# A change to a kernel

A Trainium2 kernel in raw Bass. Each change is traced through the code before it is run; then its result is given, and at the end why.

## The inputs

From the reference program:

~~~python
D_MODEL = 1024
BATCH = 1
SEQ = 512
DEPTH = 2
N_META = 16
BLOCK_Q = 128
MIX_WIDTH = D_MODEL // 2
V_HEAD_DIM = 64
MLA_HEADS = MIX_WIDTH // V_HEAD_DIM
QK_NOPE_DIM = 64
QK_ROPE_DIM = 32
QK_HEAD_DIM = QK_NOPE_DIM + QK_ROPE_DIM
Q_LORA_RANK = 3 * D_MODEL // 8
KV_LORA_RANK = D_MODEL // 4
ROPE_BASE = 10000.0
CONV_WIDTH = MIX_WIDTH
CONV_K = 3
S5_WIDTH = MIX_WIDTH
S5_GROUP = 16
S5_GROUPS = S5_WIDTH // S5_GROUP
S5_STATE = 64
N_BRANCH = 3
D_FF = 128 * ((8 * D_MODEL // 3 + 127) // 128)
ALPHA = (2.0 * DEPTH) ** 0.25
BETA = (8.0 * DEPTH) ** -0.25
LN_EPS = 1e-5
RMS_EPS = 1e-6
IN_SPLITS = (Q_LORA_RANK, KV_LORA_RANK, QK_ROPE_DIM, CONV_WIDTH, CONV_WIDTH, CONV_WIDTH, S5_WIDTH, N_BRANCH * D_MODEL)
D_IN = sum(IN_SPLITS)
kernel_name = "hybrid_mla_shortconv_s5_deepnorm_macaron"
~~~

The reference program's inputs, by name, type and shape:

~~~text
x: float32 [1, 512, 1024]
meta: float32 [16, 1024]
ffn1_w_gate: float32 [2, 1024, 2816]
ffn1_w_up: float32 [2, 1024, 2816]
ffn1_w_down: float32 [2, 2816, 1024]
ln1_g: float32 [2, 1024]
ln1_b: float32 [2, 1024]
w_in: float32 [2, 1024, 5792]
mla_q_norm_g: float32 [2, 384]
mla_w_uq: float32 [2, 384, 768]
mla_kv_norm_g: float32 [2, 256]
mla_w_ukv: float32 [2, 256, 1024]
mla_w_o: float32 [2, 512, 1024]
conv_w: float32 [2, 3, 512]
conv_b: float32 [2, 512]
conv_w_out: float32 [2, 512, 1024]
s5_a_re: float32 [2, 32, 64]
s5_a_im: float32 [2, 32, 64]
s5_log_dt: float32 [2, 32]
s5_b_re: float32 [2, 32, 64, 16]
s5_b_im: float32 [2, 32, 64, 16]
s5_c_re: float32 [2, 32, 16, 64]
s5_c_im: float32 [2, 32, 16, 64]
s5_d: float32 [2, 32, 16]
s5_w_glu: float32 [2, 512, 512]
s5_b_glu: float32 [2, 512]
s5_w_out: float32 [2, 512, 1024]
w_o: float32 [2, 1024, 1024]
ln2_g: float32 [2, 1024]
ln2_b: float32 [2, 1024]
ffn2_w_gate: float32 [2, 1024, 2816]
ffn2_w_up: float32 [2, 1024, 2816]
ffn2_w_down: float32 [2, 2816, 1024]
ln3_g: float32 [2, 1024]
ln3_b: float32 [2, 1024]
~~~

## The kernel

This version passes the check below. Parts that the changes do not touch are left out, as marked.

~~~python
import numpy as np
import concourse.bass as bass
from concourse import mybir
from contextlib import ExitStack
P = 128
D_MODEL, SEQ, DEPTH, N_META = 1024, 512, 2, 16
L = SEQ + N_META
HALF = L // 2
TB = 3
SUM_AT = 272
MIX = D_MODEL // 2
HEADS, NOPE, ROPE, VDIM = 8, 64, 32, 64
# ... lines 13 to 19 left out
KD, NF, MT = D_MODEL // P, D_FF // P, MIX // P
TC = 8
NC = L // TC
# ... lines 23 to 73 left out
PC_GB, PC_D = 69, 73
PC_N = 77
# ... lines 76 to 81 left out
class Span:
    def __init__(self, first, blocks):
        self.half, self.blocks = (L - first) // 2, blocks
        self.tok = self.half // blocks
        self.all = slice(first, L)
        self.halves = [slice(first, first + self.half), slice(first + self.half, L)]
# ... lines 88 to 96 left out
    def done(self, ins):
        ins.then_inc(self.sem, 1)
        self.n += 1
        self.wait()
# ... lines 101 to 113 left out
def build(nc, t):
# ... lines 115 to 118 left out
    with ctx:
        UNIT = L * 4
        base = (nc.sbuf_base + 31) // 32 * 32
        ctx.enter_context(nc.sbuf_tensor("arena", [P, ARENA_WORDS], f32))
# ... lines 123 to 140 left out
        U = lambda k: m0 + k * UNIT
# ... lines 142 to 147 left out
        par, _ = new("par", [P, PC_N])
# ... lines 149 to 161 left out
        cl_at = end(TC * 2 * 512)
# ... lines 163 to 167 left out
        cl = at("s5_out", [P, TC, 2, 512], f32, cl_at)
        lfS = at("s5_in_states", [P, 2, PAIRS, GROUP, TC], f32, end(2 * PAIRS * GROUP * TC))
# ... lines 170 to 172 left out
        ug = at("s5_u", [P, TC, MT, NC], f32, U(0))
# ... lines 174 to 186 left out
        back = at("s5_back", [P, 4, HALF], f32, U(10))
        K = at("s5_toeplitz", [P, MT, TC, P], f32, lfT_at)
        yh = at("s5_y_hi", [P, MT, L], f32r, U(41))
        yl = at("s5_y_lo", [P, MT, L], f32r, U(45))
# ... lines 191 to 208 left out
        ghf, yhf, ohf, shf, mhf = (v.bitcast(f32) for v in (gh, yh, oh, sh, mh))
        kvh3, kvl3 = (v[:, 0:2 * L].rearrange("p (k t) -> p k t", k=2) for v in (kvh, kvl))
        ps = ctx.enter_context(nc.psum_tensor("ps", [P, 8, 512], f32))
        pair = lambda k, sp=EVERY: ps[:, 2 * k:2 * k + 2, 0:sp.half]
        two = lambda ap: ap.rearrange("p (h t) -> p h t", h=2)
        HALVES = [slice(0, HALF), slice(HALF, L)]
        def sem(name):
            return ctx.enter_context(nc.semaphore(name))
# ... lines 217 to 226 left out
        dve_step, passed = sem("dve_step"), sem("passed")
# ... lines 228 to 242 left out
        k_zero, k_ready, k_taken, y_ready, y_taken, gelu_done, yh_done, y_split = (
            sem("k_zero"), sem("k_ready"), sem("k_taken"), sem("y_ready"), sem("y_taken"), sem("gelu_done"),
            sem("yh_done"), sem("y_split"))
# ... lines 246 to 342 left out
        def _(pool):
# ... lines 344 to 356 left out
            def root(l, which, h):
                sp = norm_span(l * 3 + which)
                pool.wait_ge(ln_var, (l * 3 + which) * 2 + (h + 1))
                v = tok_root[0:sp.tok, h, 0:sp.blocks]
                pool.tensor_tensor(v, v, minus_half[0:sp.tok, :].to_broadcast([sp.tok, sp.blocks]),
# ... lines 362 to 393 left out
        def _(pe):
# ... lines 395 to 458 left out
            def layer_norm_sums(n, h):
                pe.wait_ge(ln_sums, n * 3 + (h + 3))
                sp = norm_span(n)
                for src, bank in ((stat[:, 1], 4 + h), (stat[:, 2], 6 + h)):
                    for j in range(sp.blocks):
                        t0 = sp.halves[h].start + j * sp.tok
                        ins = nc.tensor.matmul(ps[0:sp.tok, bank, SUM_AT + j:SUM_AT + j + 1], src[:, t0:t0 + sp.tok],
                                               ones[:, 0:1], start=True, stop=True)
                    ins.then_inc(ln_stat, 1)
            def spread(n, h, src, bank):
                sp = norm_span(n)
                for j in range(sp.blocks):
                    ins = nc.tensor.matmul(ps[:, bank, j * sp.tok:(j + 1) * sp.tok],
                                           src[0:sp.tok, h, j:j + 1].to_broadcast([sp.tok, P]), ident[0:sp.tok, 0:sp.tok],
# ... lines 473 to 481 left out
            def last_tiles(l, which, c, hi, lo, nk):
# ... lines 483 to 485 left out
                for h in range(2):
                    for d in range(WHOLE, KD):
# ... lines 488 to 494 left out
                        for p, (w, x) in enumerate(((w_hi, hi), (w_hi, lo), (w_lo, hi))):
# ... lines 496 to 499 left out
                            for k in range(nk):
                                ins = nc.tensor.matmul(ps[:, bank, 0:sp.half], w[:, s, k * P:(k + 1) * P],
# ... lines 502 to 558 left out
            def turn_inputs(l, n):
# ... lines 560 to 564 left out
                for k in range(4):
                    ins = nc.tensor.transpose(ps[:, 4 + n % 4, k * P:(k + 1) * P],
# ... lines 567 to 581 left out
            def s5_states_in(l):
                pe.wait_ge(u_stacked, l * 128 + 128)
                pe.wait_ge(lf_taken, l * 8 + 8)
                for m in range(MT):
                    pe.wait_ge(m1_taken, l * (N_M1 - 1) + (STATES_AT + m + 1))
                    for ri in range(2):
                        for q in range(4):
                            for g in range(2):
                                p = 4 * m + q
                                ins = nc.tensor.matmul(ps[64 * g:64 * g + 64, 2 * m + ri, q * NC:(q + 1) * NC],
# ... lines 592 to 616 left out
            def s5_toeplitz(l):
                pe.wait_ge(cl_ready, l + 1)
                for m in range(MT):
                    for q in range(4):
                        p = 4 * m + q
                        for ri in range(2):
                            ins = nc.tensor.matmul(ps[32 * q:32 * q + 32, 2 + m, 0:TC * 32],
# ... lines 624 to 627 left out
            def s5_outputs(l):
# ... lines 629 to 631 left out
                for m in range(MT):
                    a = 2 * (m % 2)
                    if m >= 2:
                        pe.wait_ge(y_taken, l * MT + (m - 1))
                    for j in range(TC):
                        for bank, (lo, up) in enumerate(((0, 4), (4, 8))):
# ... lines 638 to 640 left out
                            nc.tensor.matmul(ps[:, a + bank, (s0 - lo) * NC:4 * NC], K[:, m, j, :],
                                             ug[:, s0 - j:up - j, m, :], start=j == 0, stop=False,
                                             skip_group_check=True)
                    for s in range(TC):
                        for ri in range(2):
                            for q in range(4):
                                p = 4 * m + q
                                ins = nc.tensor.matmul(
                                    ps[32 * q:32 * q + 32, a + s // 4, (s % 4) * NC:(s % 4 + 1) * NC],
                                    cl[:, s, ri, p * 32:(p + 1) * 32], X[:, ri, p, :],
                                    start=False, stop=ri == 1, skip_group_check=True)
                    ins.then_inc(y_ready, 1)
            def glu(l):
                pe.wait_ge(conv_taken, l * 3 * MT + 3 * MT)
                by_tiles(l, [pair(k) for k in GLU_PAIR], B_GLU, yh, yl, y_split, l * MT, nk=MT,
                         free=[None, None, (y_taken, l * MT + MT - 1), (y_taken, l * MT + MT)])
            def values(l):
                pe.wait_ge(lat_ready, l * 5 + 5)
                for k in range(2):
# ... lines 660 to 662 left out
                    for i in range(NQ):
                        if k == 0 and i % 2 == 0:
                            pe.wait_ge(glu_sig, l * MT + (1, 2, 3)[i // 2])
                        tok = slice(k * L + i * P, k * L + (i + 1) * P)
                        for n, (x, w) in enumerate(((kvh, w_hi), (kvl, w_hi), (kvh, w_lo))):
                            ins = nc.tensor.matmul(ps[:, V_BANK[i], :], x[:, tok], w[:, s, 0:HEADS * VDIM],
# ... lines 669 to 675 left out
            def heads(l):
# ... lines 677 to 699 left out
                def scores(h0, b, j):
# ... lines 701 to 704 left out
                    if j < NQ - 1:
                        ins = nc.tensor.matmul(ps[:, j % 2, 0:q0 + P], qT[0:QKD, b, q0:q0 + nq],
                                               kT[0:QKD, b, 0:q0 + P], start=True, stop=True)
                    else:
                        for h in range(2):
                            ins = nc.tensor.matmul(ps[0:nq, h, 0:HALF], qT[0:QKD, b, q0:q0 + nq],
                                                   kT[0:QKD, b, h * HALF:(h + 1) * HALF], start=True, stop=True)
                    ins.then_inc(s_done, 1)
                def transposes(h0, b, j):
# ... lines 714 to 717 left out
                    for k in range(j + 1):
                        k0, nk = QT[k]
                        if nk == P:
                            ins = nc.tensor.transpose(ps[:, 2 + buf, k * nq:(k + 1) * nq],
                                                      pr[0:nq, buf, k0:k0 + P], ident[0:nq, 0:nq])
                        else:
                            ins = nc.tensor.matmul(ps[0:nk, 2 + buf, k * nq:(k + 1) * nq],
# ... lines 725 to 735 left out
                def values_sum(h0, b, parts=(0, 1)):
                    for k in range(NQ):
                        k0, nk = QT[k]
                        for part in parts:
# ... lines 740 to 744 left out
                            ins = nc.tensor.matmul(
                                ps[64 * part:64 * part + 64, 4 + 2 * b + part, q0 - first:end - first],
# ... lines 747 to 821 left out
            for n in range(WARM):
                nc.tensor.matmul(ps[:, 7, 0:P], ones[:], ones[:], start=True, stop=True)
# ... lines 824 to 838 left out
        def _(act):
# ... lines 840 to 868 left out
            def norm_tile(l, which, k, h):
# ... lines 870 to 873 left out
                if h == 0:
                    ACTV(xh[:, k, sp.halves[0]], ps[:, 1 + 2 * (k % 2), 0:sp.half], ACT.Identity,
                         bias=par[:, col:col + 1]).then_inc(ln_hi, 1)
                    return
                ACTV(z[:, k, sp.halves[1]], z[:, k, sp.halves[1]], ACT.Identity, bias=par[:, col:col + 1]).then_inc(ln_out[1], 1)
# ... lines 879 to 882 left out
            def norm_out(l, which, k):
                col = PC_LN + which * 16 + 8 + k
                sp = norm_span(l * 3 + which)
                if which == 2:
                    act.wait_ge(x_ready[0], (l * 3 + which + 1) * KD + (k + 1))
                    ACTV(z[:, k, sp.halves[0]], ps[:, 1 + 2 * (k % 2), 0:sp.half], ACT.Identity,
                         bias=par[:, col:col + 1]).then_inc(ln_out[0], 1)
# ... lines 890 to 951 left out
            def take_turned(l, n):
                act.wait_ge(lf_turned, l * 8 + (n + 1))
                ACTV(lfT[:, n % 2, 4 * (n // 2):4 * (n // 2) + 4],
                     ps[:, 4 + n % 4, :].rearrange("p (q n) -> p q n", q=4)).then_inc(lf_taken, 1)
            def take_toeplitz(l):
                wait_apart(act, k_zero, l + 1)
                for m in range(MT):
                    act.wait_ge(k_ready, l * MT + (m + 1))
                    for q in range(4):
                        r = slice(32 * q, 32 * q + 32)
                        ACTV(K[r, m, :, r], ps[r, 2 + m, 0:TC * 32].rearrange("p (j o) -> p j o", j=TC)).then_inc(k_taken, 1)
# ... lines 963 to 981 left out
            for l in range(DEPTH):
# ... lines 983 to 985 left out
                act.dma_start(par[:], t["par"][ds(l, 1)].rearrange("a p c -> (a p) c")).then_inc(par_in, 16)
# ... lines 987 to 990 left out
                for n in range(N_M1):
                    c = B_M1 + n
                    if n == MT:
                        wait_apart(act, m1_taken, l * (N_M1 - 1) + (MT + 4))
                        for qg in range(8):
                            act.dma_start(u8[:, qg].rearrange("p m c -> p (m c)"),
                                          ug[GROUP * qg:GROUP * (qg + 1)].rearrange("h s m c -> h s (m c)")
# ... lines 998 to 1006 left out
                    if n < MT:
                        for h in range(2):
                            out = ug[:, :, n, h * HC:(h + 1) * HC]
                            ins = ACTV(out, src[:, h].rearrange("p (c s) -> p s c", s=TC))
# ... lines 1011 to 1021 left out
                for m in range(MT):
                    act.wait_ge(y_taken, l * MT + (m + 1))
                    ACTV(ug[:, :, m], ug[:, :, m], ACT.Gelu_apprx_tanh).then_inc(gelu_done, 1)
# ... lines 1025 to 1028 left out
                for m in range(MT):
# ... lines 1030 to 1033 left out
                    ACTV(two(stat[:, m]), pair(GLU_PAIR[m]), ACT.Sigmoid,
                         bias=par[:, PC_GB + m:PC_GB + m + 1]).then_inc(glu_sig, 1)
                for k in range(2):
                    round_ahead(l, B_V + k)
                for k in range(NQ):
                    act.wait_ge(v_done, l * NQ + (k + 1))
                    ACTV(V[:, k], ps[:, V_BANK[k], :]).then_inc(v_taken, 1)
# ... lines 1041 to 1054 left out
                def exps(i, b, j):
# ... lines 1056 to 1060 left out
                    src, dst = (ps[:, j % 2, 0:q0 + P], pr[:, buf, 0:q0 + P]) if nq == P else (
# ... lines 1062 to 1064 left out
                def copy_t(i, b, j):
# ... lines 1066 to 1068 left out
                    if nq == P:
                        ins = ACTV(PT[:, 0:j + 1, q0:q0 + P],
                                   ps[:, bank, 0:(j + 1) * P].rearrange("p (k q) -> p k q", q=P))
                    else:
                        ACTV(PT[:, 0:j, q0:q0 + nq], ps[:, bank, 0:j * nq].rearrange("p (k q) -> p k q", q=nq))
                        ins = ACTV(PT[0:nq, j, q0:q0 + nq], ps[0:nq, bank, j * nq:(j + 1) * nq])
                    ins.then_inc(pt_done, 1)
                def take_o(i, b):
                    wait_apart(act, pv_done, 2 * (l * HEADS) + i * 4 + 2 * (b + 1))
                    for part in range(2):
                        first, end = PV_AT[part:part + 2]
                        ins = ACTV(olf[64 * b:64 * b + 64, ds(i, 1), first:end].rearrange("p a t -> p (a t)"),
                                   ps[64 * part:64 * part + 64, 4 + 2 * b + part, 0:end - first])
# ... lines 1082 to 1131 left out
        def _(dve):
            tt, ts, stt = nc.vector.tensor_tensor, nc.vector.tensor_scalar, nc.vector.scalar_tensor_tensor
            MUL, ADD, SUB = ALU.mult, ALU.add, ALU.subtract
# ... lines 1135 to 1137 left out
            def split_tile(st, hi, lo, rest, after=None):
                st.done(ts(hi, rest, 1.0, None, MUL))
                return tt(lo, rest, hi.bitcast(f32), SUB)
            def layer_norm(l, which, st, scale, bd):
# ... lines 1142 to 1144 left out
                def take(k):
                    dve.wait_ge(chunk_done, done_at(l, bd + k))
                    ins = stt(two(z[:, k, sp.all]), pair(k % 2, sp), scale, two(z[:, k, sp.all]), MUL, ADD)
                    follow(ins, z_taken, t0 + (k + 3))
                def add_tile(k):
                    st.done(tt(pair(2, sp), pair(2, sp), two(z[:, k, sp.all]), ADD))
                def add_square(k, square):
                    dve.wait_ge(ln_square, n * 12 + square)
                    st.done(tt(pair(3, sp), pair(3, sp), two(stat[:, 3 + k % 2, sp.all]), ADD))
                def take_half(k, h):
# ... lines 1155 to 1159 left out
                    ins = stt(z[:, k, cols], ps[:, HALF_BANK[h][k - WHOLE], 0:sp.half], scale, z[:, k, cols], MUL, ADD)
                    follow(ins, z_half[h], n * 4 + (k - 3) + 4 * h)
                    total = ps[:, 4 + h, 0:sp.half]
                    st.done(tt(total if k < KD - 1 else stat[:, 1, cols], total, z[:, k, cols], ADD))
                def add_half_square(k, h, square):
                    cols, total = sp.halves[h], ps[:, 6 + h, 0:sp.half]
                    dve.wait_ge(ln_square, n * 12 + square)
                    return tt(total if k < KD - 1 else stat[:, 2, cols], total, stat[:, 3 + k % 2, cols], ADD)
                if which == 1:
                    take(0)
                    take(1)
                dve.wait_ge(ln_stat, n * 5 + 3)
                st.done(ts(pair(3, sp), pair(2, sp), 1.0 / (2 * P), None, MUL))
                for k in range(KD):
                    ins = tt(two(z[:, k, sp.all]), two(z[:, k, sp.all]), pair(3, sp), SUB)
                follow(ins, ln_dev, n + 1)
                if which != 1:
                    take(0)
                st.done(ts(pair(2, sp), two(z[:, 0, sp.all]), 1.0, None, MUL))
                if which != 1:
                    take(1)
                add_tile(1)
                for k in (2, 3):
                    take(k)
# ... lines 1184 to 1192 left out
                def tail(h):
                    cols = sp.halves[h]
                    mean, root = ps[:, 4 + h, 0:sp.half], ps[:, 6 + h, 0:sp.half]
                    scaled = lambda k: z[:, k, cols] if h else ps[:, 1 + 2 * (k % 2), 0:sp.half]
                    sums, squares = (ps[0:sp.tok, b + h, SUM_AT:SUM_AT + sp.blocks] for b in (4, 6))
                    m_, v_, t_ = (v[0:sp.tok, h, 0:sp.blocks] for v in (tok_mean, tok_root, tok_tmp))
                    dve.wait_ge(ln_stat, n * 5 + (4 + 2 * h))
                    follow(ts(m_, sums, 1.0 / D_MODEL, None, MUL), ln_mean, n * 2 + (h + 1))
                    st.done(tt(t_, m_, m_, MUL))
                    dve.wait_ge(ln_stat, n * 5 + (5 + 2 * h))
                    st.done(stt(v_, squares, 1.0 / D_MODEL, t_, MUL, SUB))
                    ts(v_, v_, LN_EPS / ALPHA ** 2, None, ADD).then_inc(ln_var, 1)
                    dve.wait_ge(ln_wide, n * 4 + (2 * h + 3))
                    dev = lambda k: tt(z[:, k, cols], z[:, k, cols], mean, SUB)
# ... lines 1207 to 1214 left out
                    for k in range(KD + 1):
                        if k < KD:
# ... lines 1217 to 1221 left out
                            stt(scaled(k), z[:, k, cols], par[:, col:col + 1], root, MUL, MUL).then_inc(ln_scaled, 1)
                        if k + 3 < KD:
                            st.done(dev(k + 3))
                        if k and h == 0:
                            dve.wait_ge(ln_hi, m * KD + k)
                            col = PC_LN + which * 16 + k - 1
                            stt(xl[:, k - 1, cols], scaled(k - 1), par[:, col + 8:col + 9],
                                xhf[:, k - 1, cols], ADD, SUB).then_inc(x_ready[h], 1)
# ... lines 1230 to 1236 left out
            def layer_norm_shift(sp):
                tt(stat[:, 1, sp.all], z[:, 0, sp.all], z[:, 1, sp.all], ADD).then_inc(ln_sums, 1)
            def ffn(l, b0, w, st):
                sp = stream(l) if w else EVERY
                for part, ((f0, nf), at_) in enumerate(zip(PARTS, PART_AT)):
                    bu, bd = b0 + at_, b0 + at_ + 2 * nf
                    t0 = takes_at(l, 2 * w, part)
                    for f in range(nf):
# ... lines 1245 to 1249 left out
                        st.done(ts(gh[:, f, sp.all], glf[:, f, sp.all], 1.0, None, MUL))
                        tt(gl[:, f, sp.all], glf[:, f, sp.all], ghf[:, f, sp.all], SUB).then_inc(hid_done, 1)
                        if w == 0:
                            tables_beside(l, part, f, st)
                        if w == 1 and part == 0:
                            for k in ((f,), (f, f + 2))[f >= 4]:
                                cols = sp.halves[0]
                                tt(z[:, k, cols], xhf[:, k, cols], xlf[:, k, cols], ADD)
# ... lines 1258 to 1261 left out
                    for d in range(KD):
                        dve.wait_ge(chunk_done, done_at(l, bd + d))
                        ins = stt(two(z[:, d, sp.all]), pair(d % 2, sp), 0.5 / ALPHA, two(z[:, d, sp.all]), MUL, ADD)
# ... lines 1265 to 1287 left out
            def s5_angles(l, st):
# ... lines 1289 to 1292 left out
                st.done(ts(q(5), q(4), TWO_PI_INV, ROUND, MUL, ADD))
                st.done(ts(q(5), q(5), ROUND, None, SUB))
                for c in (PI_A, PI_B, PI_C):
                    st.done(stt(q(4), q(5), -c, q(4), MUL, ADD))
                ts(q(4), q(4), SIN_MAX, -SIN_MAX, ALU.min, ALU.max).then_inc(trig_in, 1)
            def s5_turn(l, st):
# ... lines 1299 to 1301 left out
                st.done(ts(q(7), q(7), -2.0, 1.0, MUL, ADD))
# ... lines 1303 to 1305 left out
                for k in range(3):
# ... lines 1307 to 1311 left out
                    tt(re, q(8), q(9), SUB)
                    st.done(ts(im, q(10), 2.0, None, MUL))
                    mag = up
            def s5_coefficients(l, st):
# ... lines 1316 to 1318 left out
                st.done(tt(q(8), q(8), q(9), ADD))
                st.done(ts(q(8), q(8), -0.5, 1.5, MUL, ADD))
# ... lines 1321 to 1324 left out
                st.done(tt(q(5), q(5), q(8), ADD))
                nc.vector.reciprocal(q(5), q(5))
                st.done(ts(q(8), s5lam[:, 0], -1.0, None, ADD))
# ... lines 1328 to 1331 left out
                tt(q(3), q(3), q(4), ADD)
                st.done(tt(q(6), q(6), q(7), SUB))
                tt(s5cf[:, 0], q(3), q(5), MUL)
                tt(s5cf[:, 1], q(6), q(5), MUL)
                st.done(ts(q(11), q(8), 1.0, None, MUL))
                dve.wait_ge(b_in, l * 32 + 32)
            def cmul(st, out, ar, ai, br, bi, n):
# ... lines 1339 to 1345 left out
                tt(out[0], f(p4[0]), f(p4[1]), SUB)
                st.done(tt(out[1], f(p4[2]), f(p4[3]), ADD))
# ... lines 1348 to 1350 left out
            def in_step(l, j, st):
# ... lines 1352 to 1355 left out
                br, bi = own if j == 0 else [lfS[:, n, :, :, TC - j] for n in range(2)]
                cmul(st, [lfS[:, n, :, :, TC - 1 - j] for n in range(2)], each(s5lam[:, 0], GROUP),
                     each(s5lam[:, 1], GROUP), br, bi, GROUP)
                if j == TC - 1:
                    dve.sem_inc(lf_ready, 1)
            def turn_step(l, d, st):
                wr, wi = turns
                if d == 0:
                    dve.memset(wr[:, :, 0:1], 1.0)
                    dve.memset(wi[:, :, 0:1], 0.0)
                    for n in range(2):
                        ins = ts(turns[n][:, :, 1], turn[:, n], 1.0, None, MUL)
# ... lines 1368 to 1374 left out
            def out_step(l, j, st):
                if j == 1:
                    dve.wait_ge(c_in, l * 16 + 16)
                    st.done(ts(cl[:, 0, 1], cl[:, 0, 1], -1.0, None, MUL))
# ... lines 1379 to 1386 left out
                tt(cl[:, j, 0], p4[0], p4[1], ADD)
                st.done(tt(cl[:, j, 1], p4[2], p4[3], SUB))
                if j == TC - 1:
                    dve.sem_inc(cl_ready, 1)
            def conv_tile(l, m, st):
# ... lines 1392 to 1397 left out
                taken(ts(two(stat[:, 0]), there(0), 1.0, None, MUL), 0)
                taken(tt(two(conv_u[:, 2:]), two(stat[:, 0]), there(1), MUL), 1)
                tap = lambda j: par[:, PC_CW + 4 * j + m:PC_CW + 4 * j + m + 1]
                st.done(ts(stat[:, 0], conv_u[:, 2:], tap(2), par[:, PC_CB + m:PC_CB + m + 1], MUL, ADD))
                for j in (1, 0):
                    st.done(stt(stat[:, 0], conv_u[:, j:j + L], tap(j), stat[:, 0], MUL, ADD))
                taken(tt(two(zlf[:, m]), two(stat[:, 0]), there(2), MUL), 2)
                split_tile(st, zh[:, m], zl[:, m], zlf[:, m]).then_inc(conv_done, 1)
            def scan_begin(l, st):
                dve.wait_ge(x_ready[1], l * 24 + 16)
                dve.memset(decays[:, :, 0:1], 0.0)
                ts(decays[:, :, 1:NC], decay[:].unsqueeze(2).to_broadcast([P, PAIRS, NC - 1]), 1.0, None, MUL)
                st.done(dve.memset(X[:, :, :, 0:1].rearrange("p r q c -> p (r q) c"), 0.0))
                N = NC - 1
                t2 = [stat[:, n, 0:4 * N].rearrange("p (q c) -> p q c", q=4) for n in range(2)]
                for m in range(MT):
                    dve.wait_ge(f_ready, l * MT + (m + 1))
                    fr, fi = (ps[:, 2 * m + n, 0:4 * NC].rearrange("p (q c) -> p q c", q=4)[:, :, 0:N] for n in range(2))
                    wr, wi = (v[:, 4 * m:4 * m + 4, 1:NC] for v in turns)
                    gr, gi = (X[:, n, 4 * m:4 * m + 4, 1:NC] for n in range(2))
                    tt(gr, fr, wr, MUL)
                    tt(t2[0], fi, wi, MUL)
                    tt(gi, fi, wr, MUL)
                    follow(tt(t2[1], fr, wi, MUL), f_taken, l * MT + (m + 1))
                    tt(gr, gr, t2[0], ADD)
                    ins = tt(gi, gi, t2[1], SUB)
                    st.done(ins)
            def scan(l, st):
                for n in range(2):
                    y = X[:, n].rearrange("p q c -> p (q c)")
                    ins = nc.vector.tensor_tensor_scan(y, decays[:].rearrange("p q c -> p (q c)"), y, 0.0, MUL, ADD)
                st.done(ins)
            def scan_turned_back(l, m, st):
                a, b, c, d = (back[:, n] for n in range(4))
                wr, wi = (v[:, 4 * m:4 * m + 4].rearrange("p q c -> p (q c)") for v in turns)
                yr, yi = (X[:, n, 4 * m:4 * m + 4].rearrange("p q c -> p (q c)") for n in range(2))
                tt(a, yr, wr, MUL)
                tt(b, yi, wi, MUL)
                tt(c, yr, wi, MUL)
                st.done(tt(d, yi, wr, MUL))
                tt(yr, a, b, SUB)
                ins = tt(yi, c, d, ADD)
                if m < MT - 1:
                    st.done(ins)
                else:
                    follow(ins, scan_done, l + 1)
                    dve.memset(K[:], 0.0).then_inc(k_zero, 1)
            def latent_sums(l, st):
                for n, (src, k1, m0_) in enumerate(((cqf, 3, MT), (kvf, 2, MT + 3))):
                    for k in range(k1):
                        dve.wait_ge(m1_taken, l * (N_M1 - 1) + (m0_ + k + 5))
                        dst = stat[:, 3 + n] if k == 0 else stat[:, 0]
                        ins = tt(dst, src[:, k], src[:, k], MUL)
                        if k:
                            st.done(ins)
                            ins = tt(stat[:, 3 + n], stat[:, 3 + n], stat[:, 0], ADD)
                        if k < k1 - 1:
                            st.done(ins)
                    ins.then_inc(rms_sums, 1)
                dve.wait_ge(chunk_done, done_at(l, B_M1 + N_M1 - 1))
                src = pair((N_M1 - 1) % 4)
                tt(two(kr[64:96]), src[64:96], two(rope_cos[64:96]), MUL)
                follow(tt(two(stat[64:96, 2]), src[96:128], two(rope_sin[96:128]), MUL), kr_taken, l + 1)
                tt(kr[64:96], kr[64:96], stat[64:96, 2], ADD).then_inc(kr_done, 1)
            def latent_stats(l):
                dve.wait_ge(rms_stat, l * 2 + 2)
                for n, width in enumerate((QR, KVR)):
                    ins = ts(two(stat[:, 3 + n]), pair(2 + n), 1.0 / width, RMS_EPS, MUL, ADD)
                ins.then_inc(rms_taken, 1)
            def latents_begin(l, st):
                for v in (kvh, kvl):
                    dve.memset(v[:, 2 * L:2 * L + P].bitcast(f32), 0.0)
                dve.wait_ge(rms_sd, l + 1)
                for n in range(2):
                    ins = nc.vector.reciprocal(stat[:, 3 + n], stat[:, 3 + n])
                st.done(ins)
            def latent_tiles(l, n, st):
                src, hi, lo, k1, col = ((cqf, cqh, cql, 3, PC_QG), (kvf, kvh3, kvl3, 2, PC_KG))[n]
                for k in range(k1):
                    g = par[:, col + k:col + k + 1]
                    st.done(tt(src[:, k], src[:, k], stat[:, 3 + n], MUL))
# ... lines 1479 to 1496 stand in the diff
                    tt(tok(slf[:, m]), gelu, tok(stat[:, m]), MUL).then_inc(glu_out, 1)
            def heads(l, st):
                scale = QKD ** -0.5
                at_head = lambda i, b: l * HEADS + i * 2 + b
                def rope_q(i, b):
                    dve.wait_ge(chunk_done, done_at(l, B_HEAD + 4 * b) + i * 8)
                    src = pair(3 - b)
                    tt(two(qT[64:96, b]), src[64:96], two(rope_cos[64:96]), MUL)
                    follow(tt(two(stat[64:96, 1 + b]), src[96:128], two(rope_sin[96:128]), MUL),
                           q_turned, at_head(i, b) + 1)
                    tt(qT[64:96, b], qT[64:96, b], stat[64:96, 1 + b], ADD).then_inc(q_ready, 1)
                def row_max(i, b, j):
                    q0, nq = QT[j]
                    col = NQ * b + j
                    dve.wait_ge(s_done, at_head(i, b) * NQ + (j + 1))
                    if nq == P:
                        diag, row, ax = ps[:, j % 2, q0:q0 + P], ps[:, j % 2, 0:q0 + P], AX.X
                    else:
                        diag, row, ax = ps[0:nq, 1, q0 - HALF:L - HALF], pair(0)[0:nq], AX.XY
                    st.done(tt(diag, diag, mask[0:nq, 0:nq], ADD))
                    st.done(nc.vector.tensor_reduce(small[0:nq, 0, col:col + 1], row, ax, ALU.max))
                    ts(small[0:nq, 1, col:col + 1], small[0:nq, 0, col:col + 1], -scale, None,
                       MUL).then_inc(nb_ready, 1)
                def normalise(i, b, j):
                    q0, nq = QT[j]
                    col, buf = NQ * b + j, (NQ * b + j) % 2
                    dve.wait_ge(p_exp, at_head(i, b) * NQ + (j + 1))
                    st.done(nc.vector.reciprocal(small[0:nq, 3, col:col + 1], small[0:nq, 2, col:col + 1]))
                    n = q0 + nq
                    ts(pr[0:nq, buf, 0:n], pr[0:nq, buf, 0:n], small[0:nq, 3, col:col + 1], None,
                       MUL).then_inc(p_ready, 1)
                def take_branch(i, b):
                    dve.wait_ge(conv_sig, at_head(i, b) + 1)
                    dve.wait_ge(chunk_done, done_at(l, B_HEAD + 4 * b + 3) + i * 8)
                    sp = stream(l)
                    dst = mlf[:, ds(i * 2 + b, 1), sp.all].rearrange("p a (h t) -> p (a h) t", h=2)
                    stt(dst, two(stat[:, 0, sp.all]), 1.0, pair(3 - b, sp), ADD, MUL).then_inc(conv_mul, 1)
                def head(i, b, i_next, last=False):
                    row_max(i, b, 0)
                    row_max(i, b, 1)
                    normalise(i, b, 0)
                    normalise(i, b, 1)
                    row_max(i, b, 2)
                    row_max(i, b, 3)
                    normalise(i, b, 2)
                    normalise(i, b, 3)
                    row_max(i, b, 4)
                    take_branch(i, b)
                    normalise(i, b, 4)
                    if not last:
                        rope_q(i_next, 1 - b)
                dve.wait_ge(glu_out, l * MT + MT)
                rope_q(0, 0)
                with loop(dve, 0, HEADS // 2 - 1) as i:
                    st.enter(i, 30)
                    head(i, 0, i)
                    head(i, 1, i + 1)
                    st.leave(HEADS // 2 - 1)
                head(HEADS // 2 - 1, 0, HEADS // 2 - 1)
                head(HEADS // 2 - 1, 1, 0, last=True)
            def split_branches(l, st):
                for m in range(MT):
                    st.done(ts(sh[:, m], slf[:, m], 1.0, None, MUL))
                    tt(sl[:, m], slf[:, m], shf[:, m], SUB).then_inc(s_split, 1)
                dve.wait_ge(o_done, l * HEADS + HEADS)
                for m in range(MT):
                    st.done(ts(oh[:, m], olf[:, m], 1.0, None, MUL))
                    tt(ol[:, m], olf[:, m], ohf[:, m], SUB).then_inc(o_split, 1)
            def merge(l, st):
                sp = stream(l)
                with loop(dve, 0, KD // 2) as i:
                    st.enter(i, 6)
                    for b in range(2):
                        k = ds(i * 2 + b, 1)
                        flat = lambda ap: ap[:, k, sp.all].rearrange("p a t -> p (a t)")
                        for r in range(2):
                            n = 2 * b + r
                            dve.wait_ge(gate_sig, l * 2 * KD + i * 4 + (n + 3))
                            dve.wait_ge(chunk_done, done_at(l, B_MERGE + 2 * n + 1) + i * 8)
                            ins = stt(two(stat[:, 2, sp.all]), two(stat[:, n % 2, sp.all]), 1.0,
                                      pair(2 * (n % 2) + 1, sp), ADD, MUL)
                            follow(ins, merge_mul, l * 2 * KD + i * 4 + (n + 3))
                            st.done(tt(flat(mlf), flat(mlf), stat[:, 2, sp.all], ADD))
                        tt(flat(z), flat(xhf), flat(xlf), ADD)
                        st.done(ts(flat(mh), flat(mlf), 1.0, None, MUL))
                        tt(flat(ml), flat(mlf), flat(mhf), SUB).then_inc(mix_done, 1)
# ... lines 1583 to 1593 left out
            for h in range(2):
                for k in range(KD):
# ... lines 1596 to 1599 left out
                    ts(xh[:, k, HALVES[h]], z[:, k, HALVES[h]], 1.0, None, MUL).then_inc(first_hi, 1)
                    dve.wait_ge(first_hi, h * KD + k + 1)
                    tt(xl[:, k, HALVES[h]], z[:, k, HALVES[h]], xhf[:, k, HALVES[h]], SUB).then_inc(x_ready[h], 1)
# ... lines 1603 to 1633 left out
def _layout(inp):
# ... lines 1635 to 1643 left out
    a["par"] = np.ascontiguousarray(np.concatenate(cols, 2))
# ... lines 1645 to 1680 left out
~~~

## The check

Each version is built for the chip and then run in the instruction-level simulator with its race detector on. The run must end, and the outputs must be finite and agree with the reference within bounds. A version can fail by a data race, a semaphore race, a deadlock, NaN or inf, wrong values, a read of memory that it has not written, or a refusal by the build. The simulator fills memory that was never written with NaN and refuses most reads of bytes that still belong to an earlier tile.

## Change 1, to the kernel above

~~~diff
--- before.py
+++ after.py
@@ -1479,18 +1479,25 @@
                     st.done(ts(hi[:, k], src[:, k], g, None, MUL))
                     stt(lo[:, k], src[:, k], g, hi[:, k].bitcast(f32), MUL, SUB).then_inc(lat_ready, 1)
             def s5_outputs(l, st):
-                for m in range(MT):
-                    dve.wait_ge(y_ready, l * MT + (m + 1))
-                    half = lambda ap: ap.rearrange("p (h s) c -> p h s c", h=2)
+                half = lambda ap: ap.rearrange("p (h s) c -> p h s c", h=2)
+                tok = lambda ap: ap.rearrange("p (c s) -> p c s", s=TC)
+                def take(m):
                     stt(half(ug[:, :, m]), half(ug[:, :, m]), par[:, PC_D + m:PC_D + m + 1],
                         ps[:, 2 * (m % 2):2 * (m % 2) + 2, 0:HALF].rearrange("p h (s c) -> p h s c", s=TC // 2),
                         MUL, ADD).then_inc(y_taken, 1)
-                tok = lambda ap: ap.rearrange("p (c s) -> p c s", s=TC)
-                for m in range(MT):
+                def split_gelu(m):
                     dve.wait_ge(gelu_done, l * MT + (m + 1))
                     gelu = ug[:, :, m].rearrange("p s c -> p c s")
                     st.done(ts(tok(yh[:, m]), gelu, 1.0, None, MUL))
                     tt(tok(yl[:, m]), gelu, tok(yhf[:, m]), SUB).then_inc(y_split, 1)
+                for m in range(MT - 1):
+                    dve.wait_ge(y_ready, l * MT + (m + 1))
+                    take(m)
+                dve.wait_ge(y_ready, l * MT + MT)
+                split_gelu(0)
+                take(MT - 1)
+                for m in range(1, MT):
+                    split_gelu(m)
                 for m in range(MT):
                     dve.wait_ge(glu_sig, l * MT + (m + 1))
                     gelu = ug[:, :, m].rearrange("p s c -> p c s")
~~~

### Trace

1. The diff, piece by piece.
   - `half` moves out of its loop, and `tok` moves from between the loops to in front of them. They are pure view makers and touch no buffer.
   - The first loop body becomes `take(m)`: `stt` on `ug[:, :, m]`, `par` and PSUM banks 0-1 or 2-3, incrementing `y_taken`. Its `y_ready` wait moves to the callers.
   - The second loop body becomes `split_gelu(m)`: a wait on `gelu_done`, writes of `yh[:, m]` and `yl[:, m]`, an increment of `y_split`.
   - The new order is take 0, 1, 2, then a wait for `y_ready` at `l * MT + MT`, split 0, take 3, then splits 1, 2, 3. The old order was takes 0-3, then splits 0-3.
   - The `glu_sig` loop after it is context, and it still uses `tok` from the enclosing function.

2. Names and operands. `half` is one lambda used by `take`, and `m` is now a parameter, so no late binding arises. For m = 3 the PSUM slice is `2 * (3 % 2)` = 2, so banks 2 and 3, and `HALF` = 264 = 4 * 66 columns of each. `ug[:, :, 3]` is [128, 8, 66], which `half` makes [128, 2, 4, 66]; the PSUM view is [128, 2, 4, 66] too. There is one PSUM tensor input, one SBUF tensor input and one pointer scalar, and the Trainium skill allows one PSUM tensor input to a VectorE instruction. The output is SBUF. No operand is new, and nothing is allocated.

3. Counts for layer 0 (MT = 4). `y_ready` is waited for at 1, 2, 3 and 4, each once. `y_taken` rises to 1, 2, 3 on takes 0-2 and to 4 on take 3. `gelu_done` is waited for at 1, 2, 3, 4 and `y_split` rises to 4. Layer 1 adds 4 to each. The number of `st.done` calls is the same, one per split; `done` increments its semaphore, bumps `n` and waits on the spot, so a different place in the stream leaves its counting whole.

4. Can the new order deadlock? Split 0 now stands in front of take 3.
   - Split 0 needs `gelu_done` 1. ACT raises it in `ACTV(ug[:, :, m], ug[:, :, m], ACT.Gelu_apprx_tanh)` for m = 0 after `act.wait_ge(y_taken, l * MT + (m + 1))`, that is 1, given by take 0. ACT's m = 0 trip needs nothing of take 3.
   - The wait for `y_ready` 4 precedes split 0. PE gives it after its m = 3 trip, which waits for `y_taken` at `l * MT + (m - 1)` = 2, given by take 1. It does not need `gelu_done`.
   - After `y_ready` 4 PE enters `glu` and may stop there for `y_split` or for `y_taken` 3 or 4. Take 3 no longer needs PE at all, so a stopped PE holds nothing back.
   - ACT's m = 3 trip waits for `y_taken` 4. Take 3 follows split 0, which needs only ACT's m = 0 trip.
   - What ACT runs in front of the gelu loop is partly left out. To close a cycle it would have to wait for take 3 or a later result; the printed users of `y_taken` are ACT's own gelu loop and PE. No printed line closes a cycle.

5. PE against take 1 and take 3 on banks 2-3. PE's m = 3 matmuls write banks 2 and 3 only after `y_taken` 2, so take 1 has read them. Take 3 reads them after `y_ready` 4, which sits on the last matmul of that trip; the Trainium skill states that MATMULs complete in program order, so one increment on the last covers the trip. The wait has merely moved in front of split 0, still ahead of take 3.

6. Does the early `y_split` 1 let PE overwrite banks that take 3 has yet to read? Formerly any `y_split` value implied `y_taken` 4. Now `y_split` = 1 can be seen while `y_taken` = 3 and banks 2-3 are still unread. `glu` carries explicit waits: `free=[None, None, (y_taken, l * MT + MT - 1), (y_taken, l * MT + MT)]`.
   - The third output waits for 3 (take 2 done, banks 0-1), the fourth for 4 (take 3 done, banks 2-3).
   - The first two outputs have no such wait and must lie in pairs 2 and 3. `GLU_PAIR` is left out. The two counted entries correspond to the only two pairs that `s5_outputs` uses, in the order in which takes 2 and 3 free them; four outputs on four pairs leave banks 4-7 for the `None` entries.
   - If `by_tiles` runs the first output over all four k before the next, the fourth `y_split` is needed first and comes after take 3 anyway. If it runs k by k, the `free` waits do the ordering.
   On the printed waits no collision follows; the exact pair order remains unseen.

7. Do banks 4-7 lose an order? Earlier DVE readers such as `latent_stats`, on `pair(2 + n)`, keep their place relative to `y_split` 1, because no other DVE work moved across it besides take 3. ACT's reading of banks 2-5 in `take_toeplitz` produces `K`, which PE used before `y_ready`. Nothing there depended on take 3.

8. Does split 0 write bytes that somebody still reads? `yh` is at `U(41)` and `yl` at `U(45)`, four units each. They may share arena space with S5 operands such as `cl`, `X` or `K`, whose full addresses are left out. PE is the reader of those in `s5_outputs`, and the question is whether its m = 3 trip could still be running. The line `dve.wait_ge(y_ready, l * MT + MT)` stands directly before `split_gelu(0)`, so all PE reads of S5 operands have ended. That is the same PE guarantee as the old order gave.

9. Does split 0 damage take 3's operands? `ug` is at `U(0)` and holds 8 * 4 * 66 = 2112 words; a unit is 528 words, so it covers units 0-3. `yh` and `yl` cover units 41-48. They are disjoint. `par` is a separate `new` buffer. Banks 2-3 are not written by split 0.

10. DVE to DVE hazards. Split 0 reads `ug[:, :, 0]`, rewritten by ACT after `y_taken` 1 and published by `gelu_done` 1. Its `ts` into `yh[:, 0]` goes through `st.done`, so the following `tt` reads a landed `yhf`. Take 3 follows that `tt` with no wait, but it reads `ug[:, :, 3]`, `par` and banks 2-3 and writes `ug[:, :, 3]`, none of which the `tt` writes; the `tt` reads tile 0. Split 1 touches tile 1, and split 3 reads `ug[:, :, 3]` only after `gelu_done` 4, so after ACT saw take 3's `y_taken` 4.

11. ACT against the moved accesses. While DVE runs split 0, ACT may run gelu 1 and 2 in place on `ug[:, :, 1]` and `ug[:, :, 2]`. Split 0 touches tile 0 and take 3 touches tile 3. PE no longer reads `ug`. The skipped-zero partitions and quadrants do not change, since every operand starts at partition 0.

12. PE against split tiles. `glu` with `y_split` and base `l * MT` can read tile 0 earlier. The `y_split` increment is on the `tt` that writes `yl[:, 0]`, behind the completed `yh[:, 0]`. Tiles 1-3 are published by 2, 3 and 4 in the same order as before. The sigmoid writes into `stat` need a finished output, so all four splits, and so come no earlier than take 3.

13. Values. Each tile gets the same `stt`, gelu and split with the same operands; only the schedule moves. The riskiest access is take 3's read of banks 2-3 after `y_split` 1 is already out, closed by the `(y_taken, l * MT + MT)` entry of `glu`; split 0's writes to `yh` and `yl` are closed by the `y_ready` wait hoisted in front. No fault follows from the printed lines; the residue is the unseen body of `by_tiles` and the unseen `GLU_PAIR`. The forecast is a pass.

Verdict before the run: it passes the check (chance of passing: 90 in 100).

### Result

The version passed the check. It also gave the right result on a Trainium2 chip.

## Why change 1 passed

A near version failed with a data race:

~~~text
RaceCondition: Single-core race (core 0)
READ(s5_out_77) without proper synchronization with prior op WRITE(s5_y_hi_98) which is DVE instruction #533, but this READ is only synchronized with DVE instructions through #531.
Prior Instruction I-20959 : DVE TensorScalarPtr wait:S[gelu_done]>=1 out=[dt.float32r@s5_y_hi_98_set:[[2112, 128], [1, 528]]] in=[dt.float32@s5_u_83_set:[[2112, 128], [1, 66], [264, 8]], 1] op0=AluOpType.mult reverse0=False op1=AluOpType.bypass reverse1=False apply_transpose=False is_tensor_scalar_addr=False is_scalar_tensor_tensor=False is_tensor_tensor_scan=False negate_second_output=False  update:S[dve_step]++1
[cut]
~~~

From that version to this one:

~~~diff
--- before.py
+++ after.py
@@ -1482,15 +1482,21 @@
                 half = lambda ap: ap.rearrange("p (h s) c -> p h s c", h=2)
                 tok = lambda ap: ap.rearrange("p (c s) -> p c s", s=TC)
-                for m in range(MT + 1):
-                    if m < MT:
-                        dve.wait_ge(y_ready, l * MT + (m + 1))
-                        stt(half(ug[:, :, m]), half(ug[:, :, m]), par[:, PC_D + m:PC_D + m + 1],
-                            ps[:, 2 * (m % 2):2 * (m % 2) + 2, 0:HALF].rearrange("p h (s c) -> p h s c", s=TC // 2),
-                            MUL, ADD).then_inc(y_taken, 1)
-                    if m:
-                        dve.wait_ge(gelu_done, l * MT + m)
-                        gelu = ug[:, :, m - 1].rearrange("p s c -> p c s")
-                        st.done(ts(tok(yh[:, m - 1]), gelu, 1.0, None, MUL))
-                        tt(tok(yl[:, m - 1]), gelu, tok(yhf[:, m - 1]), SUB).then_inc(y_split, 1)
+                def take(m):
+                    stt(half(ug[:, :, m]), half(ug[:, :, m]), par[:, PC_D + m:PC_D + m + 1],
+                        ps[:, 2 * (m % 2):2 * (m % 2) + 2, 0:HALF].rearrange("p h (s c) -> p h s c", s=TC // 2),
+                        MUL, ADD).then_inc(y_taken, 1)
+                def split_gelu(m):
+                    dve.wait_ge(gelu_done, l * MT + (m + 1))
+                    gelu = ug[:, :, m].rearrange("p s c -> p c s")
+                    st.done(ts(tok(yh[:, m]), gelu, 1.0, None, MUL))
+                    tt(tok(yl[:, m]), gelu, tok(yhf[:, m]), SUB).then_inc(y_split, 1)
+                for m in range(MT - 1):
+                    dve.wait_ge(y_ready, l * MT + (m + 1))
+                    take(m)
+                dve.wait_ge(y_ready, l * MT + MT)
+                split_gelu(0)
+                take(MT - 1)
+                for m in range(1, MT):
+                    split_gelu(m)
                 for m in range(MT):
                     dve.wait_ge(glu_sig, l * MT + (m + 1))
~~~

The weak place is the first write of `yh[:, 0]`, at the head of `split_gelu(0)`. The message shows that `s5_y_hi` shares arena bytes with `s5_out`, which is `cl`, and PE reads `cl` in every trip of `s5_outputs` through `cl[:, s, ri, p * 32:(p + 1) * 32]`, the m = 3 trip included.

The version holds because `dve.wait_ge(y_ready, l * MT + MT)` stands directly before `split_gelu(0)`. That increment sits on the last matmul of PE's m = 3 trip, and the Trainium skill says MATMULs start and complete in program order, so all reads of `cl` have ended.

In the near version, `if m:` ran the split of tile 0 in trip m = 1, when DVE had waited only for `y_ready` 2 in layer 0. The named write, with `wait:S[gelu_done]>=1`, is the `ts` into `yh[:, 0]`. A read of `s5_out` was ordered with DVE only through #531, not with write #533. The reader's instruction is cut; it is likely a PE matmul of a later trip.

Moving `take(MT - 1)` after the split stays safe: PE's m = 3 trip waits only for `y_taken` 2, and `glu` waits for 3 and 4 in its `free` list.

The trace in hindsight. The forecast was right. Step 8 decided it: it asked whether `yh` and `yl` share space with `cl`, `X` or `K` and closed it with the hoisted `y_ready` wait. The near version's message settles that doubt for `yh` and `cl`: the bytes are shared.

Recounted: `ug` is 8 * 4 * 66 = 2112 words, four units of 528, as step 9 says; `HALF` is 264 = 4 * 66.

Step 11 is false in "every operand starts at partition 0": PE's S5 matmuls write at `32 * q`, so at 0, 32, 64 and 96. The changed DVE operands do start at 0.

Step 6 rested on the left-out `GLU_PAIR` and `by_tiles`, step 4 partly on left-out ACT lines; the pass found no fault there.

To carry over. When a split or copy is moved earlier among matmul trips, check whether its destination shares arena bytes with an operand that later trips still read, and whether a wait for the last trip's increment stands before the first write.
